# Transformer block: state-space scan, blocked attention, gated mixing and SwiGLU feed-forward

A Trainium2 kernel in raw Bass, and a series of changes to it. Each change is traced through the code, then its result is given.

The sync engine streams weight chunks into the four slots of `w_raw`. ScalarE rounds each chunk into `w_hi`, VectorE writes the remainder into `w_lo`, and TensorE multiplies with both, paced by `raw_landed`, `w_hi_done`, `w_lo_done` and `gemm_steps`. Projected sections pass through `zs` and are stored to `z_d` under `z_stored`, while GpSimd and VectorE build the tables and run the scan of the state-space branch, whose outputs are summed in PSUM banks 4 to 7 and passed through Gelu. Attention then runs per head pair out of `z_d`, its partial results are combined, and gated mixing, the output projection and a feed-forward loop follow. Every engine issues its own program in order, and counted semaphores alone order one engine against another.

## The inputs

The reference program's inputs, by name, type and shape:

~~~text
x: float32 [1, 512, 1024]
g_mix: float32 [1, 1024]
w_in: float32 [1, 1024, 7168]
g_q: float32 [1, 64]
g_k: float32 [1, 64]
w_attn_proj: float32 [1, 512, 1024]
lambda_re: float32 [1, 32, 64]
lambda_im: float32 [1, 32, 64]
log_dt: float32 [1, 32]
b_re: float32 [1, 32, 64, 16]
b_im: float32 [1, 32, 64, 16]
c_re: float32 [1, 32, 16, 64]
c_im: float32 [1, 32, 16, 64]
d_skip: float32 [1, 512]
w_glu_a: float32 [1, 512, 1024]
w_glu_b: float32 [1, 512, 1024]
w_out: float32 [1, 1024, 1024]
g_ffn: float32 [1, 1024]
w_ffn_gate: float32 [1, 1024, 2816]
w_ffn_up: float32 [1, 1024, 2816]
w_ffn_down: float32 [1, 2816, 1024]
~~~

## The kernel

This version passes the check below. Parts that the changes do not touch are left out, as marked.

~~~python
from contextlib import ExitStack
import numpy as np
import concourse.bass as bass
from concourse import mybir
F32 = mybir.dt.float32
F32R = mybir.dt.float32r
ALU = mybir.AluOpType
ACT = mybir.ActivationFunctionType
AX_X = mybir.AxisListType.X
P = 128
SEQ = 512
DM = 1024
TB = SEQ // P
KT = DM // P
HD = 64
NPAIR = 4
AW = 512
FF = 2816
FT = FF // P
FB = FF // 256
EPS = 1e-6
NG = 32
NPR = NG // 2
CH = 16
CL = 8
NC = SEQ // CL
WRAW = 4
WSPL = 2
W_V0 = 0
W_U = W_V0 + 4
W_V1 = W_U + 4
W_QK = W_V1 + 4
W_V2 = W_QK + 24
W_GATE = W_V2 + 4
W_MIX = W_GATE + 16
W_OUT = W_MIX + 12
W_FFN = W_OUT + 8
W_DOWN = W_FFN + 4 * FB
W_END = W_DOWN + FT
TWO_PI = 6.283185307179586
# ... lines 41 to 43 left out
ROUND = 12582912.0
PI_BELOW = 3.1415925
NEG = -1.0e30
N_PARAMS = 3
PARAMS = 16 * N_PARAMS
SMALL = 3 + 2 * KT + CH + 4
def build(nc, t):
    with ExitStack() as ctx:
        sems = {}
        def sem(name):
            if name not in sems:
                sems[name] = ctx.enter_context(nc.semaphore(name))
            return sems[name]
        def sb(stack, name, shape, dt=F32):
            return stack.enter_context(nc.sbuf_tensor(name, shape, dt))
# ... lines 59 to 75 left out
        with nc.sbuf_tensor("early", [P, 34816], F32) as early:
            pass
        at = [0]
        def cut(arena, n, at=at):
            at[0] += n
            return arena[:, at[0] - n:at[0]]
# ... lines 82 to 137 left out
        V_AT, V_STEP = 3072, 12544
# ... lines 139 to 145 left out
        stats = off(25408, 128).rearrange("p (s n c) -> p s n c", s=2, n=TB)
        stats_nat = off(25536, 64).rearrange("p (n c) -> p n c", n=TB)
        yT_raw = off(11808, 2048).rearrange("p (m x) -> p m x", m=4)
        gate = off(17152, 8192).rearrange("p (m t) -> p m t", m=16)
        a_raw = off(0, 2048).rearrange("p (m t) -> p m t", m=4)
        a_tmp = off(2048, 2048).rearrange("p (m t) -> p m t", m=4)
        shares = off(4096, 4096).rearrange("p (i s t) -> p i s t", i=NPAIR, s=2)
        cmb = off(9728, 4 * 2 * 32).rearrange("p (x s n g) -> p x s n g", x=4, s=2, n=TB)
        shares_nat = off(9984, 64)
        shares_flat = off(10048, P)
        sgb = off(13856, 2048).rearrange("p (m t) -> p m t", m=4)
        x1 = off(0, 4096).rearrange("p (k t) -> p k t", k=KT)
        x1_sq = off(4096, 4096).rearrange("p (k t) -> p k t", k=KT)
        s_raw = off(8192, FT * SEQ).rearrange("p (m t) -> p m t", m=FT)
        sg = off(19456, 1024).rearrange("p (m t) -> p m t", m=2)
        y_out = off(4096, 4096).rearrange("p (k t) -> p k t", k=KT)
        ps = ctx.enter_context(nc.psum_tensor("ps", [P, 8, 512], F32))
        z_d = nc.dram_tensor("z_d", (9, SEQ, AW), F32, kind="Internal").ap()
        u_d = nc.dram_tensor("u_d", (NG * CH, CL, NC), F32, kind="Internal").ap()
        k_d = nc.dram_tensor("k_d", (NG, CH, CL * CH), F32, kind="Internal").ap()
        y_d = nc.dram_tensor("y_d", (NG * CH, CL, NC), F32, kind="Internal").ap()
        o_d = nc.dram_tensor("o_d", (SEQ, 4 * NPAIR), F32, kind="Internal").ap()
        w_d = nc.dram_tensor("w_d", (2, 2 * NPAIR, SEQ), F32, kind="Internal").ap()
# ... lines 169 to 182 left out
        hT_hi_done, hT_lo_done = sem("hT_hi_done"), sem("hT_lo_done")
        h2_hi_done, h2_lo_done, x1_squared, x1_added, x1_sums, norm2_eps, norm2_done, norm2_spread = (
            sem("h2_hi_done"), sem("h2_lo_done"), sem("x1_squared"), sem("x1_added"), sem("x1_sums"), sem("norm2_eps"),
            sem("norm2_done"), sem("norm2_spread"))
        ffn_evac, silu_done = sem("ffn_evac"), sem("silu_done")
        u_stored, uc_loaded = sem("u_stored"), sem("uc_loaded")
        z_stored, z_sq, z_sum, z_scaled, z_step = sem("z_stored"), sem("z_sq"), sem("z_sum"), sem("z_scaled"), sem("z_step")
        w1_filled, kall_done, kall_out = sem("w1_filled"), sem("kall_done"), sem("kall_out")
        k_stored, toep_in, xst_zeroed = sem("k_stored"), sem("toep_in"), sem("xst_zeroed")
        s_done, scan_step, xst_done, y_done = sem("s_done"), sem("scan_step"), sem("xst_done"), sem("y_done")
        y_stored, yT_hi_done, yT_lo_done = sem("y_stored"), sem("yT_hi_done"), sem("yT_lo_done")
        zt_qk_in, zt_v_in = sem("zt_qk_in"), sem("zt_v_in")
        qk_turned, scores_done, prob_done, prob_turned, o_done = (
            sem("qk_turned"), sem("scores_done"), sem("prob_done"), sem("prob_turned"), sem("o_done"))
        stats_done, stats_out, stats_in = sem("stats_done"), sem("stats_out"), sem("stats_in")
        cmb_dve, cmb_act, shares_done, shares_turned, shares_flat_done, shares_stored, spread_used, a_done, aT_hi_done, aT_lo_done = (
            sem("cmb_dve"), sem("cmb_act"), sem("shares_done"), sem("shares_turned"), sem("shares_flat_done"), sem("shares_stored"),
            sem("spread_used"), sem("a_done"),
            sem("aT_hi_done"), sem("aT_lo_done"))
        shares_spread = [sem(f"shares_spread{i}") for i in range(NPAIR)]
        glu_done, mix_mul, mix_done, mix_hi_done, mix_lo_done = (
            sem("glu_done"), sem("mix_mul"), sem("mix_done"), sem("mix_hi_done"), sem("mix_lo_done"))
        x1_in = sem("x1_in")
        s_raw_done, s_hi_done, s_lo_done = sem("mid_done"), sem("mid_hi_done"), sem("mid_lo_done")
        down_done, out_done, out_stored = sem("down_done"), sem("out_done"), sem("out_stored")
        MA_C, MA_W1, MA_K, MA_Y = 1, 5, 6, 10
        MD_W1, MD_S = 4, 5
        MA_PAIR, MD_PAIR = 11, 15
        MA_ATT, MD_ATT = MA_Y + NPAIR * MA_PAIR, MD_S + NPAIR * MD_PAIR
        def ma_probT(u):
            return 3 + u + 1
        def md_scores(u):
            return 3 + u + 1 + max(0, (u - 2) // 2)
        def md_out(n):
            return 3 + min(8, 2 * n + 4) + n + 1
        AE_U, DE_U = 0, 4
        AE_Z, DE_Z = AE_U + 18, DE_U + 18
        AE_G, DE_G = AE_Z + 16, DE_Z + 16
        AE_GLU, DE_GLU = AE_G + 8, DE_G + 8
        DE_MIX = DE_GLU + 8
        DE_OUT = DE_MIX + 8
        def wait_apart(eng, *waits):
            values = [eng.to_reg(value) for _, value in waits]
            eng.wait_ge(params_in, PARAMS)
            for (s, _), value in zip(waits, values):
                eng.wait_ge(s, value)
        def store_z(eng, sec, par):
            eng.dma_start(z_d[bass.ds(sec, 1)].rearrange("s (m p) c -> p (s m) c", p=P),
                          zs[:, bass.ds(par, 1)].rearrange("p b m c -> p (b m) c")).then_inc(z_stored, 16)
        TAB = {}
        ctx.enter_context(nc.allow_non_contiguous_dma(reason="small parameters"))
        block = ctx.enter_context(nc.Block())
        def in_cols(cc):
            return lambda j, h: t["w_in"][bass.ds((2 * j + h) * P, P), bass.ds(cc * 512, 512)]
        def cols(w, c):
            return lambda j, h: w[(2 * j + h) * P:(2 * j + h + 1) * P, c * 512:(c + 1) * 512]
        @block.sync
        def _(sp):
            def load(w, j, src, slot=None):
                if not (isinstance(w, int) and w < WRAW):
                    sp.wait_ge(w_lo_done, w - WRAW + 1)
                for h in range(2):
                    sp.dma_start(w_raw[:, j % WRAW, h * 512:(h + 1) * 512], src(j, h)).then_inc(raw_landed[j % WRAW], 16)
# ... lines 246 to 266 left out
            for j in range(CL):
                sp.dma_start(uc[(CL - 1 - j) * CH:(CL - j) * CH], ug[:, :, j, :]).then_inc(uc_loaded, 16)
            for j in range(1, 4):
                load(W_QK + j, j, in_cols(0))
            sp.wait_ge(act_evac, AE_U + 4)
            sp.wait_ge(dve_evac, DE_U + 4)
            store_z(sp, 7, 1)
            with sp.Fori(1, 6) as c:
# ... lines 275 to 289 left out
            def load_pair(i, sections):
                for s in sections:
                    load_rows(s, off(s * 512, 512), i, zt_qk_in if s < 4 else zt_k_in)
            def load_values(i):
                for g in range(3):
                    load_rows(6 + g, late[:, bass.ds((i % 2) * V_STEP + (V_AT + g * 512), 512)], i, zt_v_in)
            sp.wait_ge(z_stored, 16 * 7)
            load_pair(0, range(4))
            sp.wait_ge(z_stored, 16 * 8)
            load_pair(0, (4, 5))
            sp.wait_ge(act_evac, AE_Z)
            sp.wait_ge(dve_evac, DE_Z)
            store_z(sp, 8, 0)
            sp.wait_ge(z_stored, 16 * 9)
            load_values(0)
            sp.wait_ge(y_stored, 16 * CL)
            with sp.Fori(1, NPAIR) as i:
                load(W_GATE + 4 * i, 0, in_cols(i + 10))
                sp.wait_ge(qk_turned, 6 * i)
                load_pair(i, range(6))
# ... lines 310 to 315 left out
            for mat, c in (("b", 0), ("a", 0), ("b", 1), ("a", 1), ("p", 0), ("p", 1)):
                src = t[{"b": "w_glu_b", "a": "w_glu_a", "p": "w_attn_proj"}[mat]]
                for j in range(2):
                    sp.wait_ge(w_lo_done, w - WRAW + 1)
                    for h in range(2):
                        sp.dma_start(w_raw[:, w % WRAW, h * 512:(h + 1) * 512],
                                     cols(src, c)(j, h)).then_inc(raw_landed[w % WRAW], 16)
                    w += 1
            for c in range(2):
                for j in range(4):
                    load(W_OUT + 4 * c + j, j, cols(t["w_out"], c))
                if c == 0:
                    sp.wait_ge(aT_lo_done, 4)
                    sp.dma_start(x1, t["xt"]).then_inc(x1_in, 16)
            with sp.Fori(0, FB) as f:
                for j in range(4):
                    sp.wait_ge(w_lo_done, W_FFN - WRAW + 1 + j + 4 * f)
                    for h, name in enumerate(("w_ffn_gate", "w_ffn_up")):
                        sp.dma_start(w_raw[:, j, h * 512:(h + 1) * 512].rearrange("p (k c) -> p k c", k=2),
                                     t[name][2 * j * P:(2 * j + 2) * P, bass.ds(f * 256, 256)]
                                     .rearrange("(k p) c -> p k c", p=P)).then_inc(raw_landed[j], 16)
            def down(w, j, row):
                sp.wait_ge(w_lo_done, w - WRAW + 1)
                for h in range(2):
                    sp.dma_start(w_raw[:, j, h * 512:(h + 1) * 512],
                                 t["w_ffn_down"][bass.ds(row * P, P), h * 512:(h + 1) * 512]).then_inc(raw_landed[j], 16)
# ... lines 342 to 351 left out
        def _(pool):
            n_tab = [0]
            def tab(ins):
                n_tab[0] += 1
                ins.then_inc(pool_tab, 1)
                pool.wait_ge(pool_tab, n_tab[0])
            def tt(out, a, b, op):
                tab(pool.tensor_tensor(out, a, b, op))
            def cmul(out_r, out_i, ar, ai, br, bi, tmp):
                tt(out_r, ar, br, ALU.mult)
                tt(tmp, ai, bi, ALU.mult)
                tt(out_r, out_r, tmp, ALU.subtract)
                tt(out_i, ar, bi, ALU.mult)
                tt(tmp, ai, br, ALU.mult)
                tt(out_i, out_i, tmp, ALU.add)
# ... lines 367 to 401 left out
                cmul(apw[:, 0, k + 1:k + 1 + n, :], apw[:, 1, k + 1:k + 1 + n, :],
                     apw[:, 0, 1:1 + n, :], apw[:, 1, 1:1 + n, :], at_k(0), at_k(1),
                     toep_f[:, 0:n * NPR].rearrange("p (k q) -> p k q", k=n))
            tab(pool.tensor_scalar(apn, apw[:, 1], -1.0, None, ALU.mult))
            for_k = lambda a, n: a[:, 0:n, :].rearrange("p k q -> p q k").unsqueeze(3).to_broadcast([P, NPR, n, CH])
            for_c = lambda a, n: a.unsqueeze(2).to_broadcast([P, NPR, n, CH])
            tmp = lambda n: toep_f[:, 0:NPR * n * CH].rearrange("p (q k c) -> p q k c", q=NPR, k=n)
            cmul(aB[:, 0], aB[:, 1], for_k(apw[:, 0], CL), for_k(apw[:, 1], CL),
                 for_c(bb[:, 0, 0:NPR], CL), for_c(bb[:, 1, 0:NPR], CL), tmp(CL))
            pool.wait_ge(misc_act, MA_C)
            cmul(ca[:, 0], ca[:, 1], for_k(apw[:, 0], CL + 1), for_k(apn, CL + 1),
                 for_c(ctr[:, 0], CL + 1), for_c(ctr[:, 1], CL + 1), tmp(CL + 1))
            tab(pool.memset(bb2, 0.0))
            for h in range(2):
                rows = slice(64 * h, 64 * h + 64)
                tab(pool.tensor_copy(bb2[rows, :, :, h, :], bb[rows, :, 0:NPR, :]))
            TAB["ca"] = n_tab[0]
            small = sv[T1]
# ... lines 420 to 443 left out
            for j in range(CL):
                n = (j + 1) * CH
                pool.dma_start(toep[j * CH:(j + 1) * CH, :, CL * CH - n:CL * CH], kg[:, :, 0:n]).then_inc(toep_in, 16)
            pool.wait_ge(s_done, 1)
            pool.memset(xst, 0.0).then_inc(xst_zeroed, 1)
            pool.wait_ge(misc_act, MA_Y)
            for i in range(CL):
                pool.dma_start(y_d.rearrange("(q h c) i k -> i c q h k", q=NPR, h=2)[i],
# ... lines 452 to 454 left out
            for b in range(2):
                pool.dma_start(yT_raw[:, 2 * b:2 * b + 2], y_d.rearrange("(m p) i k -> p m (i k)", p=P)[:, 2 * b:2 * b + 2]
                               ).then_inc(yT_in, 16)
            pool.wait_ge(stats_done, NPAIR)
            by_class = o_d.rearrange("(m a b) c -> a m b c", a=4, b=4)
            for n in range(TB):
                pool.dma_start(by_class[:, :, n], stats[:, 1, n]).then_inc(stats_out, 16)
            pool.wait_ge(stats_out, 16 * TB)
            pool.dma_start(stats_nat, o_d.rearrange("(n p) c -> p n c", p=P)).then_inc(stats_in, 16)
            for c in range(2):
                for m in range(4):
                    pool.wait_ge(dve_evac, DE_G + 4 * c + m + 1)
                    g = gate[:, 8 + 4 * c + m]
                    pool.tensor_tensor(g, g, sgb[:, m], ALU.mult).then_inc(glu_done, 1)
# ... lines 469 to 472 left out
                pool.wait_ge(x1_added, k)
            pool.wait_ge(norm2_eps, 1)
            pool.tensor_tensor(norm_row[:, :], norm_row[:, :], minus_half[:, 0:1].to_broadcast([P, TB]), ALU.pow
                               ).then_inc(norm2_done, 1)
        def rounder(act):
            def hi(w, j):
                act.wait_ge(raw_landed[j % WRAW], (w - j % WRAW) // WRAW * 32 + 32 if isinstance(w, int)
                            else 8 * (w - j % WRAW) + 32)
                if not (isinstance(w, int) and w < WSPL):
                    act.wait_ge(gemm_steps, 4 * w - 4)
                nc.scalar.activation(w_hi[:, j % WSPL], w_raw[:, j % WRAW], ACT.Copy).then_inc(w_hi_done, 1)
            return hi
        def subtracter(dve):
            def lo(w, j):
                dve.wait_ge(w_hi_done, w + 1)
                nc.vector.tensor_tensor(w_lo[:, j % WSPL], w_raw[:, j % WRAW], w_hi[:, j % WSPL].bitcast(F32),
                                        ALU.subtract).then_inc(w_lo_done, 1)
            return lo
        @block.scalar
        def _(act):
            hi = rounder(act)
            def evac(out, m, w_last, func=ACT.Copy):
                act.wait_ge(gemm_steps, 4 * w_last + m + 1)
                nc.scalar.activation(out, ps[:, m], func).then_inc(act_evac, 1)
            def evac_rows(out, m, w_last):
                act.wait_ge(gemm_steps, 4 * w_last + m + 1)
                nc.scalar.activation(out, ps[:, m], ACT.Copy, scale=norm_row[:, m:m + 1]).then_inc(act_evac, 1)
            def squares(half):
                nc.scalar.activation(sq[:, half * 2048:half * 2048 + 2048], x_in_f[:, half * 2048:half * 2048 + 2048],
                                     ACT.Square).then_inc(sq_done, 1)
            act.wait_ge(gains_in, 16)
            for j in range(4):
                act.wait_ge(xt_loaded[j], 16)
                for k in (2 * j, 2 * j + 1):
                    nc.scalar.activation(hT_hi[:, k], xt[:, k], ACT.Copy, scale=gmixT[:, k:k + 1]).then_inc(hT_hi_done, 1)
                if j < 2:
                    hi(W_V0 + j, j)
# ... lines 510 to 515 left out
            nc.scalar.activation(sv[MAG], sv[ZR], ACT.Exp).then_inc(act_tab, 1)
            nc.scalar.activation(sv[M8], sv[ZR], ACT.Exp, scale=float(CL)).then_inc(act_tab, 1)
            hi(W_V0 + 3, 3)
            act.wait_ge(dve_tab, 10)
            nc.scalar.activation(sv[SIN], sv[RR], ACT.Sin).then_inc(act_tab, 1)
            nc.scalar.activation(sv[S2], sv[RR], ACT.Sin, scale=0.5).then_inc(act_tab, 1)
            hi(W_U, 0)
            nc.scalar.activation(ctr_f[:, 256:512], ctr_f[:, 256:512], ACT.Copy, scale=-1.0).then_inc(misc_act, 1)
            act.wait_ge(norm_done, 1)
            for m in (0, 2):
                evac_rows(zs[:, 0, m], m, W_V0 + 3)
            for j in range(1, 5):
                hi(W_U + j, j)
            def z_squares(c):
                act.wait_ge(act_evac, AE_Z - 12 + 2 * c)
                act.wait_ge(dve_evac, DE_Z - 12 + 2 * c)
                if not isinstance(c, int) or c > 0:
                    wait_apart(act, (z_sum, c))
                zc = zs[:, bass.ds(c % 2, 1)].rearrange("p b m c -> p (b m c)")
                nc.scalar.activation(zsq[:, 0:2048], zc, ACT.Square).then_inc(z_sq, 1)
            def z_roots(c):
                wait_apart(act, (z_sum, c + 1))
                nc.scalar.activation(z_r, z_r, ACT.Sqrt).then_inc(z_root, 1)
            def z_leaves(c):
                wait_apart(act, (z_stored, 16 * c + 32), (z_scaled, c + 1))
                store_z(act, c, c % 2)
            def z_chunk(w0, c, first):
                hi(w0 + 4 * c + 1, 1)
                if not first:
                    z_squares(c - 1)
                hi(w0 + 4 * c + 2, 2)
                hi(w0 + 4 * c + 3, 3)
                if not first:
                    z_roots(c - 1)
                hi(w0 + 4 * c + 4, 4)
                if first:
                    act.wait_ge(z_stored, 16)
                else:
                    z_leaves(c - 1)
                for m in (0, 2):
                    evac_rows(zs[:, bass.ds(c % 2, 1), m].rearrange("p b c -> p (b c)"), m, w0 + 4 * c + 3)
# ... lines 557 to 563 left out
            for f in (0, 2, 4, 6):
                act.wait_ge(w1_filled, f + 1)
                nc.scalar.activation(w1T[:, f // 4, f % 4 * 4:f % 4 * 4 + 4].rearrange("p q x -> p (q x)"),
                                     ps[:, 4 + f % 4], ACT.Copy).then_inc(misc_act, 1)
            act.wait_ge(kall_done, 1)
            nc.scalar.activation(kall_f[:, 0:512], ps[:, 4], ACT.Copy).then_inc(misc_act, 1)
            with act.Fori(2, 7) as c:
                z_chunk(W_QK, c, False)
            for b in range(4):
                act.wait_ge(y_done, b + 1)
                nc.scalar.activation(ygelu[:, b * 512:(b + 1) * 512], ps[:, 4 + b], ACT.Gelu_apprx_tanh
                                     ).then_inc(misc_act, 1)
            with act.Fori(0, NPAIR // 2) as i2:
                for b in range(2):
                    i = i2 * 2 + b
                    hi(W_GATE + 1 + 4 * i, 1)
                    for g in range(3):
                        act.wait_ge(qk_turned, 6 * i + g + 1)
                        nc.scalar.activation(qT[:, g], ps[:, 4 + g], ACT.Copy, scale=gqk[:, 2:3]).then_inc(misc_act, 1)
                    for u in range(9):
                        if u < 8:
# ... lines 585 to 595 left out
                        if u == 5:
                            act.wait_ge(yT_in, 32)
                            nc.scalar.activation(yT_hi[:, bass.ds(i, 1)].rearrange("p m (c i) -> p (m c) i", i=CL),
                                                 yT_raw[:, bass.ds(i, 1)].rearrange("p m (i c) -> p (m c) i", i=CL),
                                                 ACT.Copy).then_inc(yT_hi_done, 1)
                        if u >= 1:
                            v = u - 1
                            k0 = 0 if v // 2 else P
                            act.wait_ge(prob_turned, 8 * i + v + 1)
                            if v >= 4:
                                act.wait_ge(o_done, 4 * i + v // 2 - 1)
                            nc.scalar.activation(probT[:, v % 4, k0:512], ps[:, 6, k0:512], ACT.Copy).then_inc(misc_act, 1)
                        if u in (1, 4, 7):
                            hi(W_GATE + u // 3 + 2 + 4 * i, u // 3 + 2)
                    for m in range(4):
                        g = gate[:, bass.ds(i * 4 + m, 1)].rearrange("p b c -> p (b c)")
                        act.wait_ge(dve_evac, DE_Z + m + 1 + 4 * i)
                        nc.scalar.activation(g, g, ACT.Sigmoid).then_inc(act_evac, 1)
            w = W_MIX
            hi(w + 1, w + 1)
            hi(w + 2, w + 2)
            for m in range(4):
                evac(sgb[:, m], m, w + 1, ACT.Sigmoid)
            hi(w + 3, w + 3)
            act.wait_ge(cmb_dve, 3)
            nc.scalar.activation(cmb[:, 1], cmb[:, 0], ACT.Exp).then_inc(cmb_act, 1)
            hi(w + 4, w + 4)
            act.wait_ge(shares_turned, 1)
            nc.scalar.activation(shares_flat[0:64, :], ps[0:64, 4, 0:P], ACT.Copy).then_inc(shares_flat_done, 1)
            act.wait_ge(shares_flat_done, 1)
            act.dma_start(w_d.rearrange("s g (n t) -> (s g n) t", n=TB), shares_flat[0:64, :]).then_inc(shares_stored, 16)
            w += 4
            hi(w + 1, w + 1)
            act.wait_ge(shares_stored, 16)
            for i in range(NPAIR):
                for h in range(2):
                    act.dma_start(shares[h * HD:(h + 1) * HD, i],
                                  w_d[:, 2 * i + h].unsqueeze(0).to_broadcast([HD, 2, SEQ])).then_inc(shares_spread[i], 16)
            hi(w + 2, w + 2)
            act.wait_ge(glu_done, 4)
            for m in range(4):
                evac(sgb[:, m], m, w + 1, ACT.Sigmoid)
            hi(w + 3, w + 3)
            hi(w + 4, w + 4)
            act.wait_ge(a_done, 4)
            for k in range(4):
                nc.scalar.activation(aT_hi[:, k], a_raw[:, k], ACT.Copy).then_inc(aT_hi_done, 1)
            w += 4
            for c in range(2):
                hi(w + 1, w + 1)
                hi(w + 2, w + 2)
                for m in range(4):
                    act.wait_ge(mix_done, 4 * c + m + 1)
                    nc.scalar.activation(hT_hi[:, 4 * c + m], gate[:, 4 * c + m], ACT.Copy).then_inc(mix_hi_done, 1)
                w += 2
            def second_row(k):
                act.wait_ge(dve_evac, DE_MIX + k + 1)
                nc.scalar.activation(h2_hi[:, k], x1[:, k], ACT.Copy, scale=gffnT[:, k:k + 1]).then_inc(h2_hi_done, 1)
                nc.scalar.activation(x1_sq[:, k], x1[:, k], ACT.Square).then_inc(x1_squared, 1)
            for j in range(1, 6):
# ... lines 656 to 665 left out
            def silus(f, first=1):
                for j in range(first, 5):
                    hi(W_FFN + j + 4 * f, j)
                for m in range(2):
                    act.wait_ge(ffn_evac, 4 * f + m + 1)
                    nc.scalar.activation(sg[:, m], sg[:, m], ACT.Silu).then_inc(silu_done, 1)
            def mid_hi(row, j, q):
                act.wait_ge(gemm_steps, 4 * (W_DOWN + j - 1) + 4 * q if isinstance(q, int) else 4 * (W_DOWN + j - 1) + 4 * q)
                nc.scalar.activation(hT_hi[:, j % 2], s_raw[:, bass.ds(row, 1)].rearrange("p b c -> p (b c)"),
                                     ACT.Copy).then_inc(s_hi_done, 1)
# ... lines 676 to 689 left out
        def _(dve):
            lo = subtracter(dve)
            V = nc.vector
            n_tab = [0]
            def tab(ins):
                n_tab[0] += 1
                ins.then_inc(dve_tab, 1)
                dve.wait_ge(dve_tab, n_tab[0])
            def evac_rows(out, m, w_last):
                dve.wait_ge(gemm_steps, 4 * w_last + m + 1)
                V.tensor_scalar(out, ps[:, m], norm_row[:, m:m + 1], None, ALU.mult).then_inc(dve_evac, 1)
# ... lines 701 to 769 left out
            def z_chunk(c, first=False, also=()):
                lo(W_QK + 4 * c + 1, 1)
                for step in also[0:1]:
                    step()
                lo(W_QK + 4 * c + 2, 2)
                if not first:
                    z_sums(c - 1)
                lo(W_QK + 4 * c + 3, 3)
                for step in also[2:3]:
                    step()
                if not first:
                    z_scale(c - 1)
                lo(W_QK + 4 * c + 4, 4)
                for step in also[1:2]:
                    step()
                dve.wait_ge(z_stored, 16 * c + 16)
                for m in (1, 3):
                    evac_rows(zs[:, bass.ds(c % 2, 1), m].rearrange("p b c -> p (b c)"), m, W_QK + 4 * c + 3)
# ... lines 788 to 801 left out
            def scan(ins, sync=True):
                n_scan[0] += 1
                ins.then_inc(scan_step, 1)
                if sync:
                    dve.wait_ge(scan_step, n_scan[0])
# ... lines 807 to 834 left out
            def scan_re():
                scan(V.tensor_tensor_scan(yr, m8row_f, zr, 0.0, ALU.mult, ALU.add))
            def scan_im():
                scan(V.tensor_tensor_scan(yi, m8row_f, zi, 0.0, ALU.mult, ALU.add))
            def back_re():
                dve.wait_ge(xst_zeroed, 1)
                scan(V.tensor_tensor(cut_c(zr), cut_c(yr), cut_c(r_re), ALU.mult), False)
                scan(V.tensor_tensor(cut_c(tmp), cut_c(yi), cut_c(r_im), ALU.mult))
                to_states(0, scan, ALU.subtract)
            def back_im():
                scan(V.tensor_tensor(cut_c(zi), cut_c(yi), cut_c(r_re), ALU.mult), False)
                scan(V.tensor_tensor(cut_c(tmp), cut_c(yr), cut_c(r_im), ALU.mult))
                to_states(1, scan, ALU.add)
# ... lines 848 to 850 left out
            def add_o(i, n):
                V.tensor_copy(o_sum[:, bass.ds(2 * i, 1), n * P:(n + 1) * P].rearrange("p b t -> p (b t)"), ps[:, 7, 0:P])
                V.tensor_copy(o_sum[:, bass.ds(2 * i + 1, 1)].rearrange("p o (x y b) -> p (o b) y x", y=4, b=4)[:, n],
                              ps[:, 7, P:2 * P].rearrange("p (y x) -> p y x", y=4)).then_inc(misc_dve, 1)
            with dve.Fori(0, NPAIR // 2) as i2:
                for b in range(2):
# ... lines 857 to 887 left out
                    for m in range(4):
                        dve.wait_ge(gemm_steps, 4 * (W_GATE + 3) + m + 1 + 16 * i)
                        V.tensor_tensor(gate[:, bass.ds(i * 4 + m, 1)].rearrange("p b c -> p (b c)"), ps[:, m],
                                        norm_all[:, :], ALU.mult).then_inc(dve_evac, 1)
            n_cmb = [0]
            def step(ins, sync=True):
                n_cmb[0] += 1
                ins.then_inc(cmb_dve, 1)
                if sync:
                    dve.wait_ge(cmb_dve, n_cmb[0])
            stat = lambda s, e: (stats_nat, stats[:, 0])[1 - s].rearrange("p n (g e) -> p n g e", e=2)[:, :, :, e]
            def combine():
                dve.wait_ge(stats_in, 16)
                step(V.tensor_tensor(cmb[:, 2, 0], stat(0, 0), stat(1, 0), ALU.min))
                for s in range(2):
                    step(V.tensor_tensor(cmb[:, 0, s], cmb[:, 2, 0], stat(s, 0), ALU.subtract), s == 1)
                dve.wait_ge(cmb_act, 1)
                for s in range(2):
                    step(V.tensor_tensor(cmb[:, 3, s], cmb[:, 1, s], stat(s, 1), ALU.mult), s == 1)
                step(V.tensor_tensor(cmb[:, 2, 0], cmb[:, 3, 0], cmb[:, 3, 1], ALU.add))
                step(V.reciprocal(cmb[:, 2, 1], cmb[:, 2, 0]))
                for s in range(2):
                    ins = V.tensor_tensor(shares_nat.rearrange("p (s g n) -> p s n g", s=2, n=TB)[:, s], cmb[:, 1, s], cmb[:, 2, 1], ALU.mult)
                ins.then_inc(shares_done, 1)
            def combined(i):
                dve.wait_ge(shares_spread[i], 32)
                V.tensor_tensor(a_raw[:, i], o_sum[:, 2 * i], shares[:, i, 0], ALU.mult)
                V.tensor_tensor(a_tmp[:, i], o_sum[:, 2 * i + 1], shares[:, i, 1], ALU.mult).then_inc(spread_used, 1)
                dve.wait_ge(spread_used, i + 1)
                V.tensor_tensor(a_raw[:, i], a_raw[:, i], a_tmp[:, i], ALU.add).then_inc(a_done, 1)
            def gated(c, w):
                for m in range(4):
                    dve.wait_ge(gemm_steps, 4 * (w + 3) + m + 1)
                    dve.wait_ge(act_evac, AE_G + 4 * c + m + 1)
                    V.tensor_tensor(sgb[:, m], sgb[:, m], ps[:, m], ALU.mult).then_inc(dve_evac, 1)
            w = W_MIX
            for j in range(1, 4):
# ... lines 925 to 937 left out
            for k in range(4):
                dve.wait_ge(aT_hi_done, k + 1)
                V.tensor_tensor(aT_lo[:, k], a_raw[:, k], aT_hi[:, k].bitcast(F32), ALU.subtract
                                ).then_inc(aT_lo_done, 1)
            gated(1, w)
            w += 4
            for c in range(2):
                lo(w + 1, w + 1)
                lo(w + 2, w + 2)
                for m in range(4):
                    dve.wait_ge(gemm_steps, 4 * (w + 1) + m + 1)
                    ga = gate[:, 4 * c + m]
                    V.tensor_tensor(ga, ga, ps[:, m], ALU.mult).then_inc(dve_evac, 1)
                    dve.wait_ge(dve_evac, DE_GLU + 4 * c + m + 1)
                    dve.wait_ge(glu_done, 4 * c + m + 1)
# ... lines 953 to 958 left out
            def second_lo(k):
                dve.wait_ge(h2_hi_done, k + 1)
                V.scalar_tensor_tensor(out=h2_lo[:, k], in0=x1[:, k], scalar=gffnT[:, k:k + 1], in1=h2_hi[:, k].bitcast(F32),
                                       op0=ALU.mult, op1=ALU.subtract).then_inc(h2_lo_done, 1)
            def residual(c):
                for m in range(4):
                    dve.wait_ge(gemm_steps, 4 * (W_OUT + 4 * c + 3) + m + 1)
                    V.tensor_tensor(x1[:, 4 * c + m], x1[:, 4 * c + m], ps[:, 4 * c + m], ALU.add).then_inc(dve_evac, 1)
# ... lines 967 to 1001 left out
            def columns_done(f):
                for j in range(1, 5):
                    lo(W_FFN + j + 4 * f, j)
                swiglu(f)
            def mid_lo(row, j):
                dve.wait_ge(s_hi_done, row + 1)
                V.tensor_tensor(hT_lo[:, j % 2], s_raw[:, bass.ds(row, 1)].rearrange("p b c -> p (b c)"),
                                hT_hi[:, j % 2].bitcast(F32), ALU.subtract).then_inc(s_lo_done, 1)
# ... lines 1010 to 1024 left out
        def _(pe):
            T = nc.tensor
# ... lines 1027 to 1041 left out
            def by_token(acts, j):
                return lambda m, h, w, a: (acts[a][:, 2 * j + h, m * P:(m + 1) * P], w)
            def by_feature(acts, j):
                return lambda m, h, w, a: (w[:, m * P:(m + 1) * P], acts[a][:, 2 * j + h, :])
            def columns(w0, n, how, acts, bank_free, ready=None, bank0=0):
                for j in range(n):
                    jj = j if not isinstance(w0, int) else w0 + j
                    yield from products(w0 + j, jj, j == 0, j == n - 1, how(acts, j), bank_free,
                                        ready and (lambda m, j=j: ready(j, m)), bank0)
            def split_rows(done, base):
                def ready(j, m):
                    if m == 0:
                        pe.wait_ge(done, base + 2 * j + 2)
                return ready
            def run(gen):
                for _ in gen:
                    pass
            h_acts, y_acts, a_acts = (hT_hi, hT_lo), (yT_hi, yT_lo), (aT_hi, aT_lo)
            def gained_rows(j, m):
                if m == 0:
                    pe.wait_ge(hT_lo_done, 2 * j + 2)
# ... lines 1063 to 1076 left out
            def sums_read(m):
                if m >= 2:
                    pe.wait_ge(norm_eps, m - 1)
            run(columns(W_U, 4, by_feature, h_acts, sums_read, None, 4))
            def alternating(a0, d0):
                def free(m):
                    pe.wait_ge(act_evac if m % 2 == 0 else dve_evac, (a0 if m % 2 == 0 else d0) + m // 2 + 1)
                return free
            run(columns(W_V1, 4, by_token, h_acts, alternating(0, 0)))
            with pe.Fori(0, 2) as c:
                run(columns(W_QK + 4 * c, 4, by_token, h_acts, alternating(AE_U + 2 + 2 * c, DE_U + 2 + 2 * c)))
            pe.wait_ge(pool_tab, TAB["ca"])
            pe.wait_ge(misc_act, MA_C)
            pe.wait_ge(dve_evac, DE_U + 2)
            for f in range(8):
                if f >= 4:
                    pe.wait_ge(misc_act if f % 2 == 0 else misc_dve, (MA_C if f % 2 == 0 else 0) + (f - 4) // 2 + 1)
                for x in range(4):
                    ins = T.transpose(ps[:, 4 + f % 4, x * P:(x + 1) * P],
                                      aB[:, f // 4, f % 4 * 4 + x].rearrange("p k c -> p (k c)"), ident[:, :])
                ins.then_inc(w1_filled, 1)
            pe.wait_ge(misc_act, MA_C + 3)
            for q in range(NPR):
                for r in range(2):
# ... lines 1101 to 1106 left out
            pe.wait_ge(uc_loaded, 16 * CL)
            pe.wait_ge(misc_act, MA_K)
            pe.wait_ge(misc_dve, MD_W1)
            for r in range(2):
# ... lines 1111 to 1113 left out
                                       w1T[:, r, q, 64 * h:64 * h + 64], uc[:, 2 * q + h], start=True, stop=True)
            ins.then_inc(s_done, 1)
            with pe.Fori(4, 7) as c:
                run(columns(W_QK + 4 * c, 4, by_token, h_acts, alternating(AE_U + 2 + 2 * c, DE_U + 2 + 2 * c)))
            pe.wait_ge(xst_done, 1)
            pe.wait_ge(toep_in, 16 * CL)
            for q in range(NPR):
                out = ps[:, 4 + q // 4, q % 4 * 2 * NC:(q % 4 + 1) * 2 * NC]
                for r in range(2):
                    T.matmul(out, ca[:, r, q, 1:CL + 1].rearrange("p k c -> p (k c)"),
                             xst[:, r, q].rearrange("p h c -> p (h c)"), start=r == 0, stop=r == 1)
                for h in range(2):
                    ins = T.matmul(out[:, h * NC:(h + 1) * NC], toep[:, 2 * q + h], uc[:, 2 * q + h], start=False,
                                   stop=True, skip_group_check=True)
                if q % 4 == 3:
                    ins.then_inc(y_done, 1)
            def scores(i, n):
                heads = (slice(0, 64), slice(64, 128))
                k0 = 0 if n else P
                q = slice(n * P, (n + 1) * P)
                for h in range(2):
                    if n:
                        pe.wait_ge(misc_dve, MD_S + md_scores(2 * n - 2 + h) + MD_PAIR * i)
                    T.matmul(ps[:, 4 + h, k0:256], qT[heads[h], 0, q], kT[heads[h], 0, n * P - P + k0:n * P + P],
                             start=True, stop=True)
                for g in (1, 2):
                    for h in range(2):
                        ins = T.matmul(ps[:, 4 + h, (g + 1) * P:(g + 2) * P], qT[heads[h], g, q], kT[heads[h], g, q],
                                       start=True, stop=True)
                        if g == 2:
                            ins.then_inc(scores_done, 1)
            def turn_prob(i, u):
                pe.wait_ge(prob_done, 8 * i + u + 1)
                if u:
                    pe.wait_ge(misc_act, MA_Y + ma_probT(u - 1) + MA_PAIR * i)
                for x in range(0 if u // 2 else 1, 4):
                    ins = T.transpose(ps[:, 6, x * P:(x + 1) * P], prob[:, u % 2, x * P:(x + 1) * P], ident[:, :])
                ins.then_inc(prob_turned, 1)
            def values(i, n, b):
                pe.wait_ge(misc_act, MA_Y + ma_probT(2 * n + 1) + MA_PAIR * i)
                if n == 0:
                    pe.wait_ge(zt_v_in, 16 * 9 * i + 16 * 9)
# ... lines 1156 to 1167 left out
            with pe.Fori(0, NPAIR // 2) as i2:
                for b in range(2):
# ... lines 1170 to 1172 left out
                    def gate_bank_free(m):
                        pe.wait_ge(dve_evac, DE_Z - 3 + m + 4 * i)
                    gates = columns(W_GATE + 4 * i, 4, by_feature, h_acts, gate_bank_free)
                    for s in range(6):
                        if s < 3:
                            pe.wait_ge(misc_act, MA_Y + (-3, -2, 0)[s] + MA_PAIR * i)
                        if s == 3:
                            pe.wait_ge(misc_dve, MD_S + MD_PAIR * i)
# ... lines 1181 to 1184 left out
                        if s >= 4:
                            pe.wait_ge(misc_act, MA_Y + s - 3 + MA_PAIR * i)
                        for n in range(TB):
                            ins = T.transpose(ps[:, 4 + s % 4, n * P:(n + 1) * P], zt[:, s, n], ident[:, :])
                        ins.then_inc(qk_turned, 1)
                    next(gates)
                    pe.wait_ge(misc_act, MA_Y + 3 + MA_PAIR * i)
                    pe.wait_ge(misc_dve, MD_S + 3 + MD_PAIR * i)
                    for u in range(10):
# ... lines 1194 to 1199 left out
                        if u >= 3 and u % 2:
                            values(i, (u - 3) // 2, b)
            def by_act(a0):
                return lambda m: pe.wait_ge(act_evac, a0 + m + 1)
            def by_dve(d0):
                return lambda m: pe.wait_ge(dve_evac, d0 + m + 1)
            pe.wait_ge(yT_lo_done, 4)
            w = W_MIX
            run(columns(w, 2, by_feature, y_acts, by_dve(DE_G - 4)))
            products_b = columns(w + 2, 2, by_feature, y_acts, by_act(AE_G))
            for _ in range(5):
                next(products_b)
            pe.wait_ge(shares_done, 1)
            pe.wait_ge(misc_act, MA_ATT)
            pe.wait_ge(misc_dve, MD_ATT)
            T.transpose(ps[0:64, 4, 0:P], shares_nat, ident[:, :]).then_inc(shares_turned, 1)
            run(products_b)
            run(columns(w + 4, 2, by_feature, y_acts, by_dve(DE_G)))
            run(columns(w + 6, 2, by_feature, y_acts, by_act(AE_G + 4)))
            for c in range(2):
                run(columns(w + 8 + 2 * c, 2, by_feature, a_acts, by_dve(DE_G + 4 + 4 * c), split_rows(aT_lo_done, 0)))
            for c in range(2):
                run(columns(W_OUT + 4 * c, 4, by_feature, h_acts, by_dve(DE_GLU + 4) if c == 0 else lambda m: None,
                            split_rows(mix_lo_done, 0), 4 * c))
            def ffn(f, j):
                w = W_FFN + j + 4 * f
                pe.wait_ge(w_lo_done, w + 1)
                for m in range(4):
                    if j == 0:
                        if isinstance(f, int):
                            pe.wait_ge(dve_evac, DE_MIX + m + 1)
                        else:
                            pe.wait_ge(ffn_evac, 4 * f - 3 + m)
# ... lines 1233 to 1243 left out
            pe.wait_ge(x1_added, KT - 1)
            pe.wait_ge(dve_evac, DE_OUT)
            for n in range(TB):
                ins = T.matmul(ps[:, 4, 2 * n:2 * n + 2], x1_sq[:, 0, n * P:(n + 1) * P], ones[:, 0:2], start=True, stop=True)
# ... lines 1248 to 1283 left out
def parameters(p):
# ... lines 1285 to 1289 left out
    eye16 = np.tile(np.eye(CH, dtype=np.float32), (P // CH, 1))
    gains = [np.tile(p[name].reshape(HD, 1), (2, 1)) for name in ("g_q", "g_k")]
# ... lines 1292 to 1296 left out
def kernel(**inputs):
# ... lines 1298 to 1303 left out
    for name, a in {**large, **parameters(inputs), **constants()}.items():
# ... lines 1305 to 1308 left out
        dram[name] = nc.dram_tensor("in_" + name, a.shape, mybir.dt.from_np(a.dtype), kind="ExternalInput").ap()
    dram["out"] = nc.dram_tensor("out_0", (DM, SEQ), F32, kind="ExternalOutput").ap()
# ... lines 1311 to 1314 left out
~~~

## The check

Each version is built for the chip and then run in the instruction-level simulator with its race detector on. The run must end, and the outputs must be finite and agree with the reference within bounds. A version can fail by a data race (a PSUM bank conflict among them), a semaphore race, a deadlock, NaN or inf, wrong values, a read of memory that it has not written, or a refusal by the build. The simulator fills memory that was never written with NaN and refuses most reads of bytes that still belong to an earlier tile.

## Change 1, to the kernel above

~~~diff
--- before.py
+++ after.py
@@ -297,9 +297,6 @@
             load_pair(0, range(4))
             sp.wait_ge(z_stored, 16 * 8)
             load_pair(0, (4, 5))
-            sp.wait_ge(act_evac, AE_Z)
-            sp.wait_ge(dve_evac, DE_Z)
-            store_z(sp, 8, 0)
             sp.wait_ge(z_stored, 16 * 9)
             load_values(0)
             sp.wait_ge(y_stored, 16 * CL)
@@ -569,10 +566,18 @@
             nc.scalar.activation(kall_f[:, 0:512], ps[:, 4], ACT.Copy).then_inc(misc_act, 1)
             with act.Fori(2, 7) as c:
                 z_chunk(W_QK, c, False)
+            act.wait_ge(act_evac, AE_Z)
+            act.wait_ge(dve_evac, DE_Z)
+            store_z(act, 8, 0)
+            by_group = ygelu.rearrange("p (q h c) -> p q h c", q=NPR, h=2)
             for b in range(4):
-                act.wait_ge(y_done, b + 1)
-                nc.scalar.activation(ygelu[:, b * 512:(b + 1) * 512], ps[:, 4 + b], ACT.Gelu_apprx_tanh
-                                     ).then_inc(misc_act, 1)
+                act.wait_ge(y_done, 1 + max(0, b - 1))
+                if b < 2:
+                    nc.scalar.activation(by_group[:, 0:8, b], ps[:, 4 + b].rearrange("p (q c) -> p q c", q=8),
+                                         ACT.Gelu_apprx_tanh).then_inc(misc_act, 1)
+                else:
+                    nc.scalar.activation(ygelu[:, b * 512:(b + 1) * 512], ps[:, 4 + b], ACT.Gelu_apprx_tanh
+                                         ).then_inc(misc_act, 1)
             with act.Fori(0, NPAIR // 2) as i2:
                 for b in range(2):
                     i = i2 * 2 + b
@@ -1117,15 +1122,33 @@
                 run(columns(W_QK + 4 * c, 4, by_token, h_acts, alternating(AE_U + 2 + 2 * c, DE_U + 2 + 2 * c)))
             pe.wait_ge(xst_done, 1)
             pe.wait_ge(toep_in, 16 * CL)
+            def y_at(q, h):
+                return (4 + h, q * NC) if q < 8 else (4 + q // 4, (q % 4 * 2 + h) * NC)
+            def from_kernel(q):
+                for h in range(2):
+                    bank, at = y_at(q, h)
+                    for c in range(2):
+                        ins = T.matmul(ps[64 * c:64 * c + 64, bank, at:at + NC], toep[:, 2 * q + h, 64 * c:64 * c + 64],
+                                       uc[:, 2 * q + h], start=False, stop=True, skip_group_check=True)
+                return ins
+            def out_rows(r, q):
+                return ca[:, r, q, 1:CL + 1].rearrange("p k c -> p (k c)")
+            for b in (2, 3):
+                for q in range(4 * b - 8, 4 * b - 4):
+                    for r in range(2):
+                        for c in range(2):
+                            for h in range(2):
+                                T.matmul(ps[64 * c:64 * c + 64, 4 + h, q * NC:(q + 1) * NC],
+                                         out_rows(r, q)[64 * h:64 * h + 64, 64 * c:64 * c + 64],
+                                         xst[64 * h:64 * h + 64, r, q, h], start=r == 0, stop=r == 1)
+                for q in range(4 * b, 4 * b + 4):
+                    at = q % 4 * 2 * NC
+                    for r in range(2):
+                        T.matmul(ps[:, 4 + b, at:at + 2 * NC], out_rows(r, q), xst[:, r, q].rearrange("p h c -> p (h c)"),
+                                 start=r == 0, stop=r == 1)
             for q in range(NPR):
-                out = ps[:, 4 + q // 4, q % 4 * 2 * NC:(q % 4 + 1) * 2 * NC]
-                for r in range(2):
-                    T.matmul(out, ca[:, r, q, 1:CL + 1].rearrange("p k c -> p (k c)"),
-                             xst[:, r, q].rearrange("p h c -> p (h c)"), start=r == 0, stop=r == 1)
-                for h in range(2):
-                    ins = T.matmul(out[:, h * NC:(h + 1) * NC], toep[:, 2 * q + h], uc[:, 2 * q + h], start=False,
-                                   stop=True, skip_group_check=True)
-                if q % 4 == 3:
+                ins = from_kernel(q)
+                if q in (7, 11, 15):
                     ins.then_inc(y_done, 1)
             def scores(i, n):
                 heads = (slice(0, 64), slice(64, 128))
~~~

The change issues the store of section 8 from ScalarE and reorders the y matmuls, with the first eight groups split by `h` over banks 4 and 5. Two things are to be checked: whether each `from_kernel` product adds to its group's `ca` and `xst` sum in `ps`, and whether the sync engine's `z_stored` wait for `16 * 8` implies that sections 4 and 5 have landed in `z_d`.

Banks 4 and 5 each open eight groups with `start=r == 0`, banks 6 and 7 four, and only then does `from_kernel` write with `start=False`. The Trainium skill's page "PSUM — Partial Sum Buffer" states that a first matmul clears the written bits of its whole bank over its quadrants, and that a later one overwrites where the bit is clear. If `start` marks such a first matmul on the chip, the product adds there only for the group opened last in a bank. That fault shows in numbers alone and raises no error.

`z_leaves(5)` waits for `z_stored` at 112, and section 5's store takes it to 128. ScalarE then waits for `gemm_steps`, `AE_Z` and `DE_Z`, not for section 5's store. Those evacuations fill half 0 of `zs` and need 112 (`16 * c + 16` at `c` = 6), so sections 5 and 8 can be in flight together.

The skill's page "DMA: Bandwidth & Descriptors" states that a later DMA's early increments can fill an earlier one's count. The wait for `16 * 8` covers section 4 but can pass before section 5 has landed, and `load_pair(0, (4, 5))` reads it. This race arises at the wait, before any number is compared.

Verdict: it fails with a semaphore race.

Result: the version failed with a semaphore race.

~~~text
SemaphoreRace: SP (I-219) waits for semaphore $145 z_stored >= 128, which can be met by Activation (I-1350) (incremented it to 128) and also by Activation (I-1379) (incremented it to 144): on hardware the wait may pass after either.
~~~

## Change 2, to the kernel above

~~~diff
--- before.py
+++ after.py
@@ -405,12 +405,16 @@
             tab(pool.tensor_scalar(apn, apw[:, 1], -1.0, None, ALU.mult))
             for_k = lambda a, n: a[:, 0:n, :].rearrange("p k q -> p q k").unsqueeze(3).to_broadcast([P, NPR, n, CH])
             for_c = lambda a, n: a.unsqueeze(2).to_broadcast([P, NPR, n, CH])
-            tmp = lambda n: toep_f[:, 0:NPR * n * CH].rearrange("p (q k c) -> p q k c", q=NPR, k=n)
-            cmul(aB[:, 0], aB[:, 1], for_k(apw[:, 0], CL), for_k(apw[:, 1], CL),
-                 for_c(bb[:, 0, 0:NPR], CL), for_c(bb[:, 1, 0:NPR], CL), tmp(CL))
+            tmp = lambda n: toep_f[:, 0:8 * n * CH].rearrange("p (q k c) -> p q k c", q=8, k=n)
+            for q in range(0, NPR, 8):
+                eight = slice(q, q + 8)
+                cmul(aB[:, 0, eight], aB[:, 1, eight], for_k(apw[:, 0], CL)[:, eight], for_k(apw[:, 1], CL)[:, eight],
+                     for_c(bb[:, 0, 0:NPR], CL)[:, eight], for_c(bb[:, 1, 0:NPR], CL)[:, eight], tmp(CL))
             pool.wait_ge(misc_act, MA_C)
-            cmul(ca[:, 0], ca[:, 1], for_k(apw[:, 0], CL + 1), for_k(apn, CL + 1),
-                 for_c(ctr[:, 0], CL + 1), for_c(ctr[:, 1], CL + 1), tmp(CL + 1))
+            for q in range(0, NPR, 8):
+                eight = slice(q, q + 8)
+                cmul(ca[:, 0, eight], ca[:, 1, eight], for_k(apw[:, 0], CL + 1)[:, eight], for_k(apn, CL + 1)[:, eight],
+                     for_c(ctr[:, 0], CL + 1)[:, eight], for_c(ctr[:, 1], CL + 1)[:, eight], tmp(CL + 1))
             tab(pool.memset(bb2, 0.0))
             for h in range(2):
                 rows = slice(64 * h, 64 * h + 64)
@@ -476,8 +480,9 @@
                                ).then_inc(norm2_done, 1)
         def rounder(act):
             def hi(w, j):
-                act.wait_ge(raw_landed[j % WRAW], (w - j % WRAW) // WRAW * 32 + 32 if isinstance(w, int)
-                            else 8 * (w - j % WRAW) + 32)
+                landed = 32 if j % WRAW else 16
+                act.wait_ge(raw_landed[j % WRAW], (w - j % WRAW) // WRAW * 32 + landed if isinstance(w, int)
+                            else 8 * (w - j % WRAW) + landed)
                 if not (isinstance(w, int) and w < WSPL):
                     act.wait_ge(gemm_steps, 4 * w - 4)
                 nc.scalar.activation(w_hi[:, j % WSPL], w_raw[:, j % WRAW], ACT.Copy).then_inc(w_hi_done, 1)
~~~

The change computes `aB` and `ca` in two halves of eight groups with a smaller `toep_f` temporary, and alters the `raw_landed` count that `hi` awaits for slot 0. Two things are to be checked: whether the halves cover `aB` and `ca` with no conflicting use of `toep_f`, and whether both halves of `w_raw[:, 0]` have landed when `hi` reads them.

`q` takes 0 and 8, so `eight` covers groups 0 to 7 and 8 to 15, all 16 of `NPR`. Every operation of `cmul` goes through `tab`, which waits for its own increment of `pool_tab` before the next is issued, so a half writes the temporary only after the earlier half's last read. The temporary needs 8 * 9 * 16 = 1,152 columns where 2,304 were used. `TAB["ca"]` is taken from `n_tab[0]` afterwards, so the twelve added increments are counted. This place holds.

`load` issues two DMAs for a chunk, one per 512 columns, and each adds 16 to `raw_landed[j % WRAW]`. `hi` reads all 1,024 columns of the slot. For `hi(W_V0 + j, j)` at `j` = 0 the wait is now 0 + 16, while the chunk brings 32.

The Trainium skill's page "DMA: Bandwidth & Descriptors" states that up to sixteen engines count separately and that DMAs in flight on one semaphore fill each other's count. Sixteen can be reached by either DMA, or by parts of both, so the wait names neither half. ScalarE can round columns of `w_raw[:, 0]` that have not arrived, a fault on the chip too.

Verdict: it fails with a semaphore race.

Result: the version failed with a semaphore race.

~~~text
SemaphoreRace: Activation (I-1162) waits for semaphore $100 raw_landed0 >= 16, which can be met by SP (I-54) (incremented it to 16) and also by SP (I-55) (incremented it to 32): on hardware the wait may pass after either.
~~~

## Change 3, to the kernel above

This one passes the check and is taken as given; later changes start from it.

~~~diff
--- before.py
+++ after.py
@@ -569,10 +569,15 @@
             nc.scalar.activation(kall_f[:, 0:512], ps[:, 4], ACT.Copy).then_inc(misc_act, 1)
             with act.Fori(2, 7) as c:
                 z_chunk(W_QK, c, False)
+            by_group = ygelu.rearrange("p (q h c) -> p q h c", q=NPR, h=2)
             for b in range(4):
-                act.wait_ge(y_done, b + 1)
-                nc.scalar.activation(ygelu[:, b * 512:(b + 1) * 512], ps[:, 4 + b], ACT.Gelu_apprx_tanh
-                                     ).then_inc(misc_act, 1)
+                act.wait_ge(y_done, 1 + max(0, b - 1))
+                if b < 2:
+                    nc.scalar.activation(by_group[:, 0:8, b], ps[:, 4 + b].rearrange("p (q c) -> p q c", q=8),
+                                         ACT.Gelu_apprx_tanh).then_inc(misc_act, 1)
+                else:
+                    nc.scalar.activation(ygelu[:, b * 512:(b + 1) * 512], ps[:, 4 + b], ACT.Gelu_apprx_tanh
+                                         ).then_inc(misc_act, 1)
             with act.Fori(0, NPAIR // 2) as i2:
                 for b in range(2):
                     i = i2 * 2 + b
@@ -1117,16 +1122,36 @@
                 run(columns(W_QK + 4 * c, 4, by_token, h_acts, alternating(AE_U + 2 + 2 * c, DE_U + 2 + 2 * c)))
             pe.wait_ge(xst_done, 1)
             pe.wait_ge(toep_in, 16 * CL)
-            for q in range(NPR):
-                out = ps[:, 4 + q // 4, q % 4 * 2 * NC:(q % 4 + 1) * 2 * NC]
+            def y_at(q, h):
+                return (4 + h, q * NC) if q < 8 else (4 + q // 4, (q % 4 * 2 + h) * NC)
+            def from_kernel(q):
+                for h in range(2):
+                    bank, at = y_at(q, h)
+                    for c in range(2):
+                        ins = T.matmul(ps[64 * c:64 * c + 64, bank, at:at + NC], toep[:, 2 * q + h, 64 * c:64 * c + 64],
+                                       uc[:, 2 * q + h], start=False, stop=True, skip_group_check=True)
+                return ins
+            def out_rows(r, q):
+                return ca[:, r, q, 1:CL + 1].rearrange("p k c -> p (k c)")
+            for q in range(8):
                 for r in range(2):
-                    T.matmul(out, ca[:, r, q, 1:CL + 1].rearrange("p k c -> p (k c)"),
-                             xst[:, r, q].rearrange("p h c -> p (h c)"), start=r == 0, stop=r == 1)
-                for h in range(2):
-                    ins = T.matmul(out[:, h * NC:(h + 1) * NC], toep[:, 2 * q + h], uc[:, 2 * q + h], start=False,
-                                   stop=True, skip_group_check=True)
-                if q % 4 == 3:
-                    ins.then_inc(y_done, 1)
+                    for c in range(2):
+                        for h in range(2):
+                            T.matmul(ps[64 * c:64 * c + 64, 4 + h, q * NC:(q + 1) * NC],
+                                     out_rows(r, q)[64 * h:64 * h + 64, 64 * c:64 * c + 64],
+                                     xst[64 * h:64 * h + 64, r, q, h], start=r == 0, stop=r == 1)
+            for q in range(8):
+                ins = from_kernel(q)
+            ins.then_inc(y_done, 1)
+            for b in (2, 3):
+                for q in range(4 * b, 4 * b + 4):
+                    at = q % 4 * 2 * NC
+                    for r in range(2):
+                        T.matmul(ps[:, 4 + b, at:at + 2 * NC], out_rows(r, q), xst[:, r, q].rearrange("p h c -> p (h c)"),
+                                 start=r == 0, stop=r == 1)
+                for q in range(4 * b, 4 * b + 4):
+                    ins = from_kernel(q)
+                ins.then_inc(y_done, 1)
             def scores(i, n):
                 heads = (slice(0, 64), slice(64, 128))
                 k0 = 0 if n else P
~~~

## Change 4, on top of change 3

~~~diff
--- before.py
+++ after.py
@@ -569,15 +569,10 @@
             nc.scalar.activation(kall_f[:, 0:512], ps[:, 4], ACT.Copy).then_inc(misc_act, 1)
             with act.Fori(2, 7) as c:
                 z_chunk(W_QK, c, False)
-            by_group = ygelu.rearrange("p (q h c) -> p q h c", q=NPR, h=2)
             for b in range(4):
-                act.wait_ge(y_done, 1 + max(0, b - 1))
-                if b < 2:
-                    nc.scalar.activation(by_group[:, 0:8, b], ps[:, 4 + b].rearrange("p (q c) -> p q c", q=8),
-                                         ACT.Gelu_apprx_tanh).then_inc(misc_act, 1)
-                else:
-                    nc.scalar.activation(ygelu[:, b * 512:(b + 1) * 512], ps[:, 4 + b], ACT.Gelu_apprx_tanh
-                                         ).then_inc(misc_act, 1)
+                act.wait_ge(y_done, b + 1)
+                nc.scalar.activation(ygelu[:, b * 512:(b + 1) * 512], ps[:, 4 + b], ACT.Gelu_apprx_tanh
+                                     ).then_inc(misc_act, 1)
             with act.Fori(0, NPAIR // 2) as i2:
                 for b in range(2):
                     i = i2 * 2 + b
~~~

The change restores the uniform Gelu loop, which waits for `y_done` at `b + 1` and copies each bank into 512 consecutive columns of `ygelu`, and leaves the matmuls as they are. Two things are to be checked: whether the group order in banks 4 and 5 matches those columns of `ygelu`, and whether `y_done` reaches every count awaited.

In the version it starts from, `y_at(q, h)` puts the first eight groups of `h` = 0 in bank 4 and of `h` = 1 in bank 5, at column `q * NC` with `NC` = 64. `ygelu` is ordered by group, then `h`, then column. The restored line copies bank 4 into columns 0 to 511, which belong to groups 0 to 3 with both values of `h`. Bank 4's columns 64 to 127 hold group 1 with `h` = 0 and land where group 0 with `h` = 1 belongs. The orders differ, which is a fault in the values.

TensorE raises `y_done` once after the first eight `from_kernel` calls and once for each `b` in `(2, 3)`, three in all. ScalarE's waits are 1, 2, 3 and 4. The first three pass, and at `b` = 3 no increment is left.

Three Gelus leave `misc_act` at 6 + 3 = 9. GpSimd's `pool.wait_ge(misc_act, MA_Y)` needs 10 before it stores `y_d`, the sync engine waits for `y_stored`, and TensorE needs 10 at `s` = 2. Nothing can move again, so the misplaced columns are never compared.

Verdict: it deadlocks.

Result: the version deadlocked.

~~~text
DeadlockException: Deadlock detected!
simulate(): machine quiescent with 15 timeline(s) still parked — deadlock:
  The program has branches, so an instruction said to be still to come may never run.
  Core 0: ACT is stuck at I-1387 (Activation, kernel.py:574): y_done (Sem159) is 3 and must be >= 4. Everything found on this core that adds to it has run; PE I-4467 (Matmult, kernel.py:1126) is the last in program order.
  Core 0: DVE is stuck at I-2579 (TensorTensor, kernel.py:488): w_hi_done (Sem104) is 41 and must be >= 42. ACT I-1411 (Activation, kernel.py:483) would add 1, but comes 6 instructions after I-1387, where ACT is stuck; 44 more instructions would add to it.
[cut]
~~~

## Change 5, on top of change 3

~~~diff
--- before.py
+++ after.py
@@ -186,6 +186,7 @@
             sem("norm2_done"), sem("norm2_spread"))
         ffn_evac, silu_done = sem("ffn_evac"), sem("silu_done")
         u_stored, uc_loaded = sem("u_stored"), sem("uc_loaded")
+        last_z_stored = sem("last_z_stored")
         z_stored, z_sq, z_sum, z_scaled, z_step = sem("z_stored"), sem("z_sq"), sem("z_sum"), sem("z_scaled"), sem("z_step")
         w1_filled, kall_done, kall_out = sem("w1_filled"), sem("kall_done"), sem("kall_out")
         k_stored, toep_in, xst_zeroed = sem("k_stored"), sem("toep_in"), sem("xst_zeroed")
@@ -297,10 +298,7 @@
             load_pair(0, range(4))
             sp.wait_ge(z_stored, 16 * 8)
             load_pair(0, (4, 5))
-            sp.wait_ge(act_evac, AE_Z)
-            sp.wait_ge(dve_evac, DE_Z)
-            store_z(sp, 8, 0)
-            sp.wait_ge(z_stored, 16 * 9)
+            sp.wait_ge(last_z_stored, 16)
             load_values(0)
             sp.wait_ge(y_stored, 16 * CL)
             with sp.Fori(1, NPAIR) as i:
@@ -569,6 +567,9 @@
             nc.scalar.activation(kall_f[:, 0:512], ps[:, 4], ACT.Copy).then_inc(misc_act, 1)
             with act.Fori(2, 7) as c:
                 z_chunk(W_QK, c, False)
+            act.wait_ge(act_evac, AE_Z)
+            act.wait_ge(dve_evac, DE_Z)
+            store_z(act, 8, 0)
             by_group = ygelu.rearrange("p (q h c) -> p q h c", q=NPR, h=2)
             for b in range(4):
                 act.wait_ge(y_done, 1 + max(0, b - 1))
@@ -1133,25 +1134,23 @@
                 return ins
             def out_rows(r, q):
                 return ca[:, r, q, 1:CL + 1].rearrange("p k c -> p (k c)")
-            for q in range(8):
-                for r in range(2):
-                    for c in range(2):
-                        for h in range(2):
-                            T.matmul(ps[64 * c:64 * c + 64, 4 + h, q * NC:(q + 1) * NC],
-                                     out_rows(r, q)[64 * h:64 * h + 64, 64 * c:64 * c + 64],
-                                     xst[64 * h:64 * h + 64, r, q, h], start=r == 0, stop=r == 1)
-            for q in range(8):
-                ins = from_kernel(q)
-            ins.then_inc(y_done, 1)
             for b in (2, 3):
+                for q in range(4 * b - 8, 4 * b - 4):
+                    for r in range(2):
+                        for c in range(2):
+                            for h in range(2):
+                                T.matmul(ps[64 * c:64 * c + 64, 4 + h, q * NC:(q + 1) * NC],
+                                         out_rows(r, q)[64 * h:64 * h + 64, 64 * c:64 * c + 64],
+                                         xst[64 * h:64 * h + 64, r, q, h], start=r == 0, stop=r == 1)
                 for q in range(4 * b, 4 * b + 4):
                     at = q % 4 * 2 * NC
                     for r in range(2):
                         T.matmul(ps[:, 4 + b, at:at + 2 * NC], out_rows(r, q), xst[:, r, q].rearrange("p h c -> p (h c)"),
                                  start=r == 0, stop=r == 1)
-                for q in range(4 * b, 4 * b + 4):
-                    ins = from_kernel(q)
-                ins.then_inc(y_done, 1)
+            for q in range(NPR):
+                ins = from_kernel(q)
+                if q in (7, 11, 15):
+                    ins.then_inc(y_done, 1)
             def scores(i, n):
                 heads = (slice(0, 64), slice(64, 128))
                 k0 = 0 if n else P
~~~

The change issues the section 8 store from ScalarE, makes the sync engine wait on a new semaphore `last_z_stored` before `load_values(0)`, and reorders the y matmuls. Two things are to be checked: whether the `z_stored` and `last_z_stored` waits are met exactly when the sections they guard have landed in `z_d`, and whether each `from_kernel` product adds to its group's earlier sum in `ps`.

`store_z` adds 16 to `z_stored` whatever section it stores. `z_leaves(5)` waits for 112, and section 5's store takes the count to 128. ScalarE then waits for `AE_Z` and `DE_Z`, whose evacuations fill half 0 of `zs` and need `z_stored` only at 112 (`16 * c + 16` at `c` = 6), and issues `store_z(act, 8, 0)` on the same semaphore. Both stores can be in flight, and a DMA's sixteen increments arrive engine by engine. `sp.wait_ge(z_stored, 16 * 8)` can therefore pass on section 8's increments while part of section 5 is missing from `z_d`, and `load_pair(0, (4, 5))` reads it.

`last_z_stored` is new in this diff, which uses it only in the wait for 16, so that wait could never be met. This second fault comes later, since the sync engine reaches the `z_stored` wait first.

Written bits belong to a bank. Banks 4 and 5 still open groups 0 to 7 and then take `from_kernel` 0 to 7; bank 6 does so with 8 to 11 and bank 7 with 12 to 15. Each bank sees the sequence of the version it starts from, so its sums are unchanged.

Verdict: it fails with a semaphore race.

Result: the version failed with a semaphore race.

~~~text
SemaphoreRace: SP (I-219) waits for semaphore $146 z_stored >= 128, which can be met by Activation (I-1350) (incremented it to 128) and also by Activation (I-1379) (incremented it to 144): on hardware the wait may pass after either.
~~~
